# A change to a kernel

A Trainium2 kernel in Tile for eight cores. Each change is traced through the code before it is run; then its result is given, and at the end why.

## The inputs

From the reference program:

~~~python
D_MODEL = 2048
BATCH = 1
SEQ = 128
DEPTH = 1
DEC_BATCH = 1
DEC_SEQ = 512
PAST_LEN = 256
GRID_W = 64
N_HEADS = 16
N_KV_HEADS = 4
HEAD_DIM = 128
Q_GROUP = N_HEADS // N_KV_HEADS
ATTN_WIDTH = N_HEADS * HEAD_DIM
KV_WIDTH = N_KV_HEADS * HEAD_DIM
WINDOW = 128
BLOCK = 128
CONV_WIDTH = D_MODEL // 2
CONV_KERNEL = 31
N_EXPERTS = 16
D_EXPERT = D_MODEL // 2
EC_FACTOR = 2
ROPE_BASE = 10000.0
EPS = 1e-6
N_MOD = 6
NEG = -1e30
SPLITS = (2 * CONV_WIDTH,
          2 * CONV_WIDTH + ATTN_WIDTH,
          2 * CONV_WIDTH + ATTN_WIDTH + KV_WIDTH,
          2 * CONV_WIDTH + ATTN_WIDTH + 2 * KV_WIDTH,
          2 * CONV_WIDTH + ATTN_WIDTH + 2 * KV_WIDTH + D_MODEL)
IN_COLS = 2 * CONV_WIDTH + ATTN_WIDTH + 2 * KV_WIDTH + 2 * D_MODEL
kernel_name = "hybrid_diffusion_conformer_swa_ec_step"
_drawn_inputs = setup_float32
def setup_float32(seed: int = 0) -> dict:
    key = jax.random.key(0)
    ks = jax.random.split(key, 32)
    f32 = jnp.float32
    nrm = lambda k, shp, s: jax.random.normal(k, shp, f32) * s
    D = D_MODEL
    return {
        "x_prompt": nrm(ks[0], (BATCH, SEQ, D), 1.0),
        "x_sample": nrm(ks[1], (DEC_BATCH, DEC_SEQ, D), 1.0),
        "c": nrm(ks[2], (DEC_BATCH, D), 1.0),
        "cache_k": nrm(ks[3], (DEC_BATCH, DEPTH, PAST_LEN, N_KV_HEADS, HEAD_DIM), 1.0),
        "cache_v": nrm(ks[4], (DEC_BATCH, DEPTH, PAST_LEN, N_KV_HEADS, HEAD_DIM), 1.0),
        "c_ctx": nrm(ks[5], (D,), 1.0),
        "w_ada": nrm(ks[6], (DEPTH, D, N_MOD * D), 0.5 * D ** -0.5),
        "b_ada": nrm(ks[7], (DEPTH, N_MOD * D), 0.01),
        "norm1_g": 1.0 + nrm(ks[8], (DEPTH, D), 0.01),
        "w_in": nrm(ks[9], (DEPTH, D, IN_COLS), D ** -0.5),
        "conv_dw": nrm(ks[10], (DEPTH, CONV_KERNEL, CONV_WIDTH), CONV_KERNEL ** -0.5),
        "conv_dw_b": nrm(ks[11], (DEPTH, CONV_WIDTH), 0.01),
        "conv_ln_g": 1.0 + nrm(ks[12], (DEPTH, CONV_WIDTH), 0.01),
        "conv_ln_b": nrm(ks[13], (DEPTH, CONV_WIDTH), 0.01),
        "w_conv_out": nrm(ks[14], (DEPTH, CONV_WIDTH, D), CONV_WIDTH ** -0.5),
        "attn_sink": nrm(ks[15], (DEPTH, N_HEADS), 0.5),
        "w_attn_out": nrm(ks[16], (DEPTH, ATTN_WIDTH, D), ATTN_WIDTH ** -0.5),
        "w_out": nrm(ks[17], (DEPTH, D, D), D ** -0.5),
        "norm2_g": 1.0 + nrm(ks[18], (DEPTH, D), 0.01),
        "w_router": nrm(ks[19], (DEPTH, D, N_EXPERTS), D ** -0.5),
        "b_router": nrm(ks[20], (DEPTH, N_EXPERTS), 0.01),
        "w_exp_gate": nrm(ks[21], (DEPTH, N_EXPERTS, D, D_EXPERT), D ** -0.5),
        "w_exp_up": nrm(ks[22], (DEPTH, N_EXPERTS, D, D_EXPERT), D ** -0.5),
        "w_exp_down": nrm(ks[23], (DEPTH, N_EXPERTS, D_EXPERT, D), D_EXPERT ** -0.5),
        "final_norm_g": 1.0 + nrm(ks[24], (D,), 0.01),
    }
def setup_float32(seed=0):
    import zlib
    import numpy as np
    out = dict(_drawn_inputs(seed))
    spreads = {}
    factors = {'cache_k': 6.151,
     'cache_v': 5.115,
     'b_ada': 4.327,
     'norm1_g': 5.971,
     'conv_dw_b': 8.0,
     'conv_ln_g': 8.0,
     'conv_ln_b': 8.0,
     'attn_sink': 8.0,
     'norm2_g': 8.0,
     'b_router': 8.0,
     'final_norm_g': 5.661}
    for name, (base, spread) in spreads.items():
        noise = np.random.default_rng([zlib.crc32(name.encode()), seed]).standard_normal(out[name].shape)
        drawn = base * np.exp(spread * noise) if base else spread * noise
        out[name] = __import__('jax').numpy.asarray(drawn.astype(out[name].dtype))
    for name, factor in factors.items():
        out[name] = (out[name] * factor).astype(out[name].dtype)
    return out
def setup_inputs():
    return {k: jnp.asarray(v).astype(jnp.bfloat16) for k, v in setup_float32(0).items()}
~~~

## The kernel

This version passes the check below. Parts that the changes do not touch are left out, as marked.

~~~python
import numpy as np
import ml_dtypes
from concourse import mybir
import concourse.bass as bass
BF = mybir.dt.bfloat16
FH = mybir.dt.float16
F32 = mybir.dt.float32
FR = mybir.dt.float32r
A = mybir.AluOpType
AF = mybir.ActivationFunctionType
AX = mybir.AxisListType
ALL = ("core_a", "core_b", "hbm")
GROUPS = [list(range(8))]
D = 2048
EPS = 1e-6
SCALE = 128 ** -0.5
def input_shard_spec():
    return {
        "cache_k": (None, None, None, ("core_a", "core_b"), None),
        "cache_v": (None, None, None, ("core_a", "core_b"), None),
        "norm1_g": (None, ALL),
        "conv_dw": (None, None, ALL),
        "conv_dw_b": (None, ALL),
        "conv_ln_g": (None, ALL),
        "conv_ln_b": (None, ALL),
        "w_conv_out": (None, None, ALL),
        "attn_sink": (None, ALL),
        "w_attn_out": (None, None, ALL),
        "w_out": (None, None, ALL),
        "norm2_g": (None, ALL),
        "w_router": (None, ALL, None),
        "w_exp_gate": (None, ALL, None, None),
        "w_exp_up": (None, ALL, None, None),
        "w_exp_down": (None, ALL, None, None),
        "final_norm_g": (ALL,),
    }
def _consts():
    d = np.arange(128)
    t = np.arange(512)
    inv = 10000.0 ** (-(np.arange(32, dtype=np.float64)) / 32)
    pos = np.where(d[:, None] < 64, (t // 64)[None, :], (t % 64)[None, :])
    ang = pos * inv[d % 32][:, None]
    rot = np.zeros((128, 128))
    for o in range(128):
        if o % 64 < 32:
            rot[o + 32, o] = -1.0
        else:
            rot[o - 32, o] = 1.0
    ident = np.eye(128)
    r = np.arange(128)
    mask_a = np.where(r[None, :] >= r[:, None], 0.0, -1e30)
    mask_b = np.where(r[None, :] <= r[:, None], 0.0, -1e30)
    base = np.where((np.arange(896)[None, :] - 384) < r[:, None], -1e-30, 0.0)
    cb = np.concatenate([ident, mask_a, mask_b, base, rot], axis=1).astype(ml_dtypes.bfloat16)
    sel = np.zeros((128, 256))
    for j in range(3):
        for c in range(4):
            sel[32 * j + c, (c % 2) * 128:(c % 2 + 1) * 128] = 1.0
    cf = np.concatenate([ident, np.tile(np.arange(64.0), (128, 1)), sel], axis=1).astype(np.float32)
    cs = np.concatenate([np.cos(ang), np.sin(ang)], axis=1).astype(np.float32)
    return cb, cf, cs
def kernel(tc, ins, outs):
    nc = tc.nc
    pid = nc.partition_id()
    cb_np, cf_np, cs_np = _consts()
# ... lines 66 to 68 left out
    V, S, G, PE = nc.vector, nc.scalar, nc.gpsimd, nc.tensor
    with tc.sbuf_pool(name="sb", bufs=1) as sb, tc.sbuf_pool(name="mp", bufs=1) as mp, \
            tc.psum_pool(name="pb", bufs=3) as pbig, tc.psum_pool(name="psm", bufs=2) as psml:
        OA, OB, OC, OZ, OG, O1, O2, OR = 0, 20, 40, 52, 62, 77.5, 98, 138
        cur = {}
        def mt(name, shape, dt, off):
            return mp.tile(shape, dt, name=name, offset=int(off * 1024))
        def seq(region, base):
            cur[region] = base
        def mn(region, name, shape, dt):
            n = int(np.prod(shape[1:])) * (2 if dt in (BF, FH) else 4)
            n = (n + 31) // 32 * 32
            t = mp.tile(shape, dt, name=name, offset=int(cur[region] * 1024))
            cur[region] += n / 1024
            return t
        def big(name):
            return pbig.tile([128, 2, 512], F32, name=name, tag="big")
        def flat(t):
            return t[:].rearrange("p a b -> p (a b)")
        def small(name, dt=F32):
            return psml.tile([128, 512 if dt == F32 else 1024], dt, name=name, tag="sm")
        def ag(dst, src, pattern="R p f -> S p R f", **kw):
            return ag2([(dst, src, dict(repeat=pattern))])[0]
        def ag2(items):
            with tc.collective(replica_groups=GROUPS, shared_outs=[d for d, _, _ in items], sems=len(items)) as cc:
                trig = []
                for (d, s_, kw), sem in zip(items, cc.sems):
                    inc = cc.remote_dma_broadcast_einops(d, s_, remote_sem=sem, **kw)
                    trig.append(cc.last_trigger)
                    cc.wait_inc(sem, inc, acquire=[d])
            return trig
        def block(outs_):
            cm = tc.collective(replica_groups=GROUPS, shared_outs=outs_, sems=len(outs_))
            return cm, cm.__enter__()
        def bc(cc, i, dst, src, **kw):
            kw = kw or dict(repeat="R p f -> S p R f")
            inc = cc.remote_dma_broadcast_einops(dst, src, remote_sem=cc.sems[i], **kw)
            t = cc.last_trigger
            cc.wait_inc(cc.sems[i], inc, acquire=[dst])
            return t
        def sync_dep(i, on):
            tc.add_manual_dep(i.ins, on.ins.name,
                              mybir.DependencyInfo(mybir.DependencyClass.Sync, mybir.DependencyReason.DATA), reason="order")
        def after(i, on):
            tc.add_manual_dep(i.ins, on.ins.name,
                              mybir.DependencyInfo(mybir.DependencyClass.NoSync, mybir.DependencyReason.DATA), reason="order")
        wq = []
        fence = [None]
        def wload(out, in_, window=3):
            i = nc.sync.dma_start(out=out, in_=in_)
            if len(wq) >= window:
                sync_dep(i, wq[-window])
            if fence[0] is not None:
                sync_dep(i, fence[0])
            wq.append(i)
        def wload2(v, src):
            h = v.shape[1] // 2
            wload(v[:, 0:h], src[:, 0:h])
            wload(v[:, h:], src[:, h:])
        def wslot(name, off, k=16):
            return mt(name, [128, k, 4096 // k], BF, off)
        cc2 = sb.tile([128, 2, 16], BF, name="cc2")
        S.dma_start(out=cc2[:, 0, :], in_=ins["c"][0].rearrange("(p j) -> p j", j=16))
        S.dma_start(out=cc2[:, 1, :], in_=ins["c_ctx"].rearrange("(p j) -> p j", j=16))
# ... lines 133 to 137 left out
        def xload(t):
            src = ins["x_sample"][0, t * 128:(t + 1) * 128, :] if t < 4 else ins["x_prompt"][0]
            wload(xt[:, t, :], src)
        xload(4)
        cb = sb.tile([128, cb_np.shape[1]], BF, name="cb")
        S.dma_start(out=cb[:, 0:128], in_=cb_d[:, 0:128])
        S.dma_start(out=n1row[:], in_=ins["norm1_g"][:, :])
        def ada(m, off):
            t = wslot(f"wada{m}", off)
            wload2(t, ins["w_ada"][0].rearrange("(p j) n -> p j n", j=16)[:, :, bass.ds(pid * 256 + m * D, 256)])
            return t
        wa = {1: ada(1, O2), 0: ada(0, O2 + 8)}
        for m in range(2):
            nc.sync.dma_start(out=brow[:, m, :], in_=ins["b_ada"][:, bass.ds(pid * 256 + m * D, 256)])
        xload(0)
        xload(1)
        cf = sb.tile([128, cf_np.shape[1]], F32, name="cf")
        ident, mask_a, mask_b, neg_base = cb[:, 0:128], cb[:, 128:256], cb[:, 256:384], cb[:, 384:1280]
        identf, iota, sel = cf[:, 0:128], cf[:, 128:192], cf[:, 192:448]
        identh = sb.tile([128, 128], FH, name="identh")
        V.tensor_copy(identh[:], ident)
        ones = sb.tile([128, 2], BF, name="ones")
        G.memset(ones[:], 1.0)
        bsel = sb.tile([1, 4], BF, name="bsel")
        G.memset(bsel[:], 0.0)
        G.memset(bsel[:, 0:2], 1.0)
        nhalf = sb.tile([128, 5], F32, name="nhalf")
        G.memset(nhalf[:], -0.5)
        th = sb.tile([128, 2, 16], F32, name="th")
        S.activation(th[:], cc2[:], AF.Tanh, scale=0.5)
        V.scalar_tensor_tensor(th[:], th[:], 1.0, cc2[:], A.add, A.mult)
        V.tensor_scalar(th[:], th[:], 0.5, None, A.mult)
        scx = sb.tile([128, 16, 4], FH, name="scx")
        V.tensor_copy(scx[:, :, 0:2].rearrange("p j c -> p c j"), th[:])
        V.tensor_tensor(scx[:, :, 2:4].rearrange("p j c -> p c j"), th[:], scx[:, :, 0:2].rearrange("p j c -> p c j"), A.subtract)
        ss1 = sb.tile([128, 5, 2], F32, name="ss1")
        rs1 = sb.tile([128, 5], F32, name="rs1")
        dg = mt("dg", [128, 6, 128], FH, OG + 12)
        def x_stats(t):
            ja = mt("junk", [128, 1024], BF, OB + (t % 2) * 4)
            jb = mt("junk", [128, 1024], BF, OB + (t % 2) * 4 + 2)
            S.activation(ja[:], xt[:, t, 0:1024], AF.Square, accum_out=ss1[:, t, 0:1])
            V.scalar_tensor_tensor(jb[:], xt[:, t, 1024:D], 1.0, xt[:, t, 1024:D], A.mult, A.mult, accum_out=ss1[:, t, 1:2])
            V.tensor_tensor(rs1[:, t:t + 1], ss1[:, t, 0:1], ss1[:, t, 1:2], A.add)
            V.tensor_scalar(rs1[:, t:t + 1], rs1[:, t:t + 1], 1.0 / D, EPS, A.mult, A.add)
            G.tensor_tensor(rs1[:, t:t + 1], rs1[:, t:t + 1], nhalf[:, 0:1], A.pow)
            V.tensor_scalar(dg[:, t, :], ident, rs1[:, t:t + 1], None, A.mult)
            if t == 4:
                V.scalar_tensor_tensor(dg[:, 5, :], ident, rs1[:, 4:5], dg[:, 4, :], A.mult, A.subtract)
        for t in xorder[:3]:
            x_stats(t)
        def mod_cols(ps, c0, m, h):
            for j in range(16):
                PE.matmul(ps[:, c0:c0 + 4], wa[m][:, j, h * 128:(h + 1) * 128], scx[:, j, :], start=j == 0, stop=False)
            b_ = brow[:, m] if m < 2 else brow2[:, m - 2]
            PE.matmul(ps[:, c0:c0 + 4], b_[:, h * 128:(h + 1) * 128], bsel[:], start=False, stop=True)
        psm = small("psm")
# ... lines 195 to 199 left out
        mc = sb.tile([128, 18], F32, name="mc")
        V.tensor_copy(mc[:], psm[:, 0:18])
        mcv = mc[:, 0:16].rearrange("p (m h l c) -> p m h l c", m=2, h=2, l=2)
        mod_mine = sb.tile([128, 2, 2, 2], F32, name="mod_mine")
        mt1 = sb.tile([128, 2, 2], F32, name="mt1")
# ... lines 205 to 208 left out
        mod_all = sb.tile([128, 8, 8], F32, name="mod_all")
# ... lines 210 to 213 left out
        wi = ins["w_in"][0].rearrange("(k p) n -> p k n", p=128)
        kva = mt("w_kva", [128, 2, 16, 128], BF, OR)
        w_kv, w_a = kva[:, 0], kva[:, 1]
        wload(w_kv, wi[:, :, bass.ds((pid % 2) * 512 + (pid // 2) * 128 + 4096, 128)])
        w_q = wslot("w_q", OR + 8)
        wload2(w_q, wi[:, :, bass.ds(pid * 256 + 2048, 256)])
        cs = mt("cs", [128, 2, 512], F32, O2 + 34)
        wload(cs[:].rearrange("p a b -> p (a b)"), cs_d[:, :])
        nc.sync.dma_start(out=cb[:, 128:], in_=cb_d[:, 128:])
        rot = sb.tile([128, 128], FR, name="rot")
        cw = sb.tile([34, 128], BF, name="cw")
        for i_, (lo, hi, nm) in enumerate(((0, 31, "conv_dw"), (31, 32, "conv_dw_b"), (32, 33, "conv_ln_g"), (33, 34, "conv_ln_b"))):
            nc.sync.dma_start(out=cw[lo:hi, :], in_=ins[nm][0] if i_ == 0 else ins[nm][:, :])
        w_gt = mt("w_gt", [128, 16, 128], BF, OR + 16)
        wload(w_gt, wi[:, :, bass.ds(pid * 128 + 1024, 128)])
        wload(w_a, wi[:, :, bass.ds(pid * 128, 128)])
        ck = sb.tile([128, 2, 128], BF, name="ck")
        nc.sync.dma_start(out=ck[:], in_=ins["cache_k"][0, 0, :, 0, :].rearrange("(b p) d -> p b d", p=128))
        cv = sb.tile([128, 2, 128], BF, name="cv")
        nc.sync.dma_start(out=cv[:], in_=ins["cache_v"][0, 0, :, 0, :].rearrange("(b p) d -> p b d", p=128))
        sink = sb.tile([128, 2], BF, name="sink")
        nc.sync.dma_start(out=sink[:], in_=ins["attn_sink"][:, :].to_broadcast([128, 2]))
        nc.sync.dma_start(out=cf[:], in_=cf_d[:, :])
        for m in range(2, 6):
            nc.sync.dma_start(out=brow2[:, m - 2, :], in_=ins["b_ada"][:, bass.ds(pid * 256 + m * D, 256)])
        w_ga = wslot("w_ga", OR + 24)
        wload2(w_ga, wi[:, :, bass.ds(pid * 256 + 5120, 256)])
        w_gb = wslot("w_gb", OR + 32)
        wload2(w_gb, wi[:, :, bass.ds(pid * 256 + 7168, 256)])
        for t in xorder[3:]:
            x_stats(t)
        hT = mt("hT", [128, 16, 640], FH, OB)
        hlo = mt("hlo", [128, 16, 128], FH, O1 + 16)
        hp = mt("hp", [128, 16, 128], F32, OG)
        for g in range(4):
# ... lines 249 to 260 left out
        for i in range(16):
# ... lines 262 to 266 left out
            if i % 8 in (1, 4, 6):
                V.tensor_scalar(hT[:, i, 0:512], ps[:, 0, :], s1, sh1, A.mult, A.add)
            else:
                S.activation(hT[:, i, 0:512], ps[:, 0, :], AF.Identity, bias=sh1, scale=s1)
        wa[2] = ada(2, OA)
        wa[3] = ada(3, OA + 8)
        w_co = mt("w_co", [128, 8, 256], BF, OR + 20)
        wload(w_co, ins["w_conv_out"][0].rearrange("(k p) n -> p k n", p=128))
        n2b = sb.tile([128, 256], BF, name="n2b")
        nc.sync.dma_start(out=n2b[:], in_=ins["norm2_g"][:, :].to_broadcast([128, 256]))
        fgb = sb.tile([128, 256], BF, name="fgb")
        nc.sync.dma_start(out=fgb[:], in_=ins["final_norm_g"][:].unsqueeze(0).to_broadcast([128, 256]))
        brb = sb.tile([128, 16], BF, name="brb")
        nc.sync.dma_start(out=brb[:], in_=ins["b_router"][:, :].to_broadcast([128, 16]))
        wrb = sb.tile([128, 2, 16], BF, name="wrb")
        nc.sync.dma_start(out=wrb[:], in_=ins["w_router"][0].rearrange("(h p) e -> p h e", p=128))
        wr = sb.tile([128, 2, 16], FR, name="wr")
        xs = sb.tile([128, 5, 256], BF, name="xs")
        nc.sync.dma_start(out=xs[:, 0:4, :], in_=ins["x_sample"][0].rearrange("(t p) d -> p t d", p=128)[:, :, bass.ds(pid * 256, 256)])
        nc.sync.dma_start(out=xs[:, 4, :], in_=ins["x_prompt"][0][:, bass.ds(pid * 256, 256)])
        def proj(w, c, name, lo=False):
            ps = big(name)
            for k in range(16):
                wt = w[:, k, c * 128:(c + 1) * 128]
                PE.matmul(ps[:, 0, :], wt, hT[:, k, 0:512], start=k == 0, stop=k == 15)
                PE.matmul(ps[:, 1, 0:128], wt, hT[:, k, 512:640], start=k == 0, stop=k == 15 and not lo)
                if lo:
                    PE.matmul(ps[:, 1, 0:128], wt, hlo[:, k, :], start=False, stop=k == 15)
            return flat(ps)[:, 0:640]
        V.tensor_copy(rot[:], cb[:, 1280:1408])
        kv_mine = mt("kv_mine", [128, 768], FH, OG + 13.5)
        ps = proj(w_kv, 0, "ps_kv", True)
        V.tensor_copy(kv_mine[:, 0:640], ps)
        V.tensor_tensor(kv_mine[:, 640:768], ps[:, 512:640], kv_mine[:, 512:640], A.subtract)
        kv_all = mt("kv_all", [128, 8, 768], FH, OC)
        ag(kv_all[:], kv_mine[:])
        seq("2", O2)
# ... lines 304 to 310 left out
        kp = mn("2", "kp", [128, 128], F32)
        kvsel = mn("2", "kvsel", [128, 2, 768], FH)
        vt = mn("2", "vt", [128, 5, 128], FH)
        ckT = mn("2", "ckT", [128, 256], FR)
        assert cur["2"] <= O2 + 24
        def rope(dst, raw, name, n):
            ps = small(name)
            PE.matmul(ps[:], rot[:], raw, start=True, stop=True)
            t2 = mt("rope_t", [128, 512], F32, rt_off)
            t1 = mt("rope_u", [128, 512], F32, rt_off + 2)
            V.tensor_tensor(t2[:], ps[:], cs[:, 1], A.mult)
            V.tensor_tensor(t1[:], raw, cs[:, 0], A.mult)
            V.tensor_tensor(dst, t1[:], t2[:], A.add)
        for h in range(2):
            ps = proj(w_q, h, f"ps_q{h}", True)
            S.copy(qf[:, h, :], ps[:, 0:512])
            S.copy(qp[:, h, :], ps[:, 512:640])
            rope(qr[:, h, :], qf[:, h, :], f"ps_rq{h}", h)
        w_ao = wslot("w_ao", OR + 8)
        wload2(w_ao, ins["w_attn_out"][0].rearrange("(k p) n -> p k n", p=128))
        sinkf = sb.tile([128, 2], F32, name="sinkf")
# ... lines 332 to 340 left out
        V.tensor_tensor(kp[:], kvsel[:, 0, 512:640], kvsel[:, 0, 640:768], A.add)
        ps = small("ps_vt", FH)
        for t in range(5):
            PE.transpose(ps[:, t * 128:(t + 1) * 128], kvsel[:, 1, t * 128:(t + 1) * 128], identh[:])
        V.tensor_copy(vt[:].rearrange("p a b -> p (a b)"), ps[:, 0:640])
        stk = mt("stk", [128, 2, 4, 128], BF, O1 + 16)
        ps = small("ps_sk", FH)
        for r in range(8):
            PE.transpose(ps[:, r * 128:(r + 1) * 128], kv_all[:, r, 512:640], identh[:])
        V.tensor_copy(stk[:].rearrange("p a g d -> p g a d"), ps[:].rearrange("p (g a d) -> p g a d", a=2, d=128))
        nc.sync.dma_start(out=outs[2][0, 0], in_=stk[:, 0])
        nc.sync.dma_start(out=outs[3][0, 0], in_=stk[:, 1])
        rows = sb.tile([128, 3, 2, 256], F32, name="rows")
        mcol = sb.tile([128, 4, 2, 2], F32, name="mcol")
        def mod_second(m):
            ps = small("ps_m")
            for h in range(2):
                mod_cols(ps, h * 4, m, h)
            m8 = sb.tile([128, 8], F32, name="m8", tag="m8", bufs=2)
            V.tensor_copy(m8[:], ps[:, 0:8])
            v = m8[:].rearrange("p (h l c) -> p h l c", h=2, l=2)
            V.tensor_tensor(mcol[:, m - 2], v[:, :, 0], v[:, :, 1], A.add)
        def mod_rows(q, m):
# ... lines 364 to 372 left out
            elif q == 1:
                for c in range(2):
                    V.scalar_tensor_tensor(rows[:, 1, c, :], pv[:, c, :], 1.0, n2b[:], A.add, A.mult)
            else:
                V.tensor_copy(rows[:, 2], pv)
        def mod_second_a():
            mod_rows(0, 2)
            mod_second(3)
            wa[4] = ada(4, OA)
            wa[5] = ada(5, OA + 8)
# ... lines 383 to 385 left out
        cwc = sb.tile([128, 34], F32, name="cwc")
        V.tensor_copy(cwc[:, 31:32], ps_cw[:, 31:32])
        for lo, hi in ((0, 31), (32, 34)):
            V.tensor_scalar(cwc[:, lo:hi], ps_cw[:, lo:hi], 0.5, None, A.mult)
        seq("1", O1)
        diag = mn("1", "diag", [128, 31, 128], BF)
        for k in range(31):
            V.tensor_scalar(diag[:, k, :], ident, cwc[:, k:k + 1], None, A.mult)
        zpad = mn("1", "zpad", [128, 700], FH)
        G.memset(zpad[:], 0.0)
        tg = mn("1", "tg", [128, 640], FH)
        zc = mn("1", "zc", [128, 640], F32)
        zch = mn("1", "zch", [128, 640], FH)
        zs_off = cur["1"]
        zsq = mn("1", "zsq", [128, 640], FH)
        zn = mn("1", "zn", [128, 640], F32)
        tz = mn("1", "tz", [128, 640], F32)
        assert cur["1"] <= O2, cur
        ps_gt = proj(w_gt, 0, "ps_gt")
        S.activation(tg[:], ps_gt, AF.Tanh, scale=0.5)
        ps_a = proj(w_a, 0, "ps_a")
        V.scalar_tensor_tensor(zpad[:, 15:527], tg[:, 0:512], 1.0, ps_a[:, 0:512], A.add, A.mult)
# ... lines 408 to 414 left out
        S.activation(zc[:], flat(ps_cv)[:, 0:640], AF.Identity, bias=cwc[:, 31:32])
        S.activation(zsq[:], zc[:], AF.Square)
        V.tensor_copy(zch[:], zc[:])
        ps_st = small("ps_st")
# ... lines 419 to 421 left out
        st_mine = sb.tile([128, 10], F32, name="st_mine")
        V.tensor_copy(st_mine[:], ps_st[:, 0:10])
        st_all = sb.tile([128, 8, 10], F32, name="st_all")
        zs_all = mt("zs_all", [128, 8, 640], FH, OZ)
        cm0, cc0 = block([st_all[:], zs_all[:]])
        bc(cc0, 0, st_all[:], st_mine[:])
        slots = [O2 + 24, OC, OA, OA + 8, O2 + 32, OR, OR + 24, O2 + 8, O2 + 16, OR + 32, OR + 16, OR + 8, O1, O1 + 8, O2,
                 O2 + 24, OC, OA, OA + 8, 24, 32, O2 + 32, OR + 24, O2 + 8]
        trig = {}
        src = []
        for e in range(2):
            for f4 in range(2):
                for nm in ("gate", "up"):
                    for q in range(2):
                        c0 = (f4 * 2 + q) * 256
                        src.append((f"we_{nm}{e}{f4}{q}", 16, ins["w_exp_" + nm][0, e].rearrange("(k p) n -> p k n", p=128)[:, :, c0:c0 + 256]))
        for n in range(4):
            for e in range(2):
                src.append((f"wd{e}{n}", 8, ins["w_exp_down"][0, e].rearrange("(k p) n -> p k n", p=128)[:, :, n * 512:(n + 1) * 512]))
        wp = {}
        def prefetch(upto):
            while len(wp) < upto:
                name, k, ap = src[len(wp)]
                t = mt(name, [128, k, 4096 // k], BF, slots[len(wp)])
                fence[0] = trig.get("h") if len(wp) >= 12 else trig.get("comb1") if len(wp) >= 8 else None
                wp[len(wp)] = t
                wload2(t, ap)
            fence[0] = None
        def piece(idx):
            prefetch(idx + 1)
            return wp[idx]
        prefetch(6)
        seq("g", OG)
        tga = mn("g", "tga", [128, 2, 640], FH)
        tgb = mn("g", "tgb", [128, 2, 640], FH)
        attm = mn("g", "attm", [128, 2, 640], FH)
        comb = mn("g", "comb", [128, 2, 640], FH)
        ccv = mn("g", "ccv", [128, 2, 640], F32)
        def gate_steps():
            for w, dst, nm in ((w_ga, tga, "ga"), (w_gb, tgb, "gb")):
                for c in range(2):
                    ps = big(f"ps_{nm}{c}")
                    for k in range(16):
                        wt = w[:, k, c * 128:(c + 1) * 128]
                        PE.matmul(ps[:, 0, :], wt, hT[:, k, 0:512], start=k == 0, stop=k == 15)
                        filled[0] = PE.matmul(ps[:, 1, 0:128], wt, hT[:, k, 512:640], start=k == 0, stop=k == 15)
                        yield
                    S.activation(dst[:, c, :], flat(ps)[:, 0:640], AF.Tanh, scale=0.5)
        filled = [None]
        gs = gate_steps()
        def filler(n):
            for _ in range(n):
                next(gs, None)
        def blk(j):
            return ([b for b in (j - 1, j, j + 1) if 0 <= b < 4], 2) if j < 4 else ([4], 0)
        def att_scores(n_, h, j):
            blocks, nctx = blk(j)
            nl = len(blocks)
            W = (nl + nctx) * 128
            w0 = 512 - nl * 128
            P = mt("P", [128, 640], FH, Poff + 1.25 * (n_ % 2))
            mx = sb.tile([128, 4], F32, name="mx", tag="mx", bufs=2)
            den = sb.tile([128, 2], F32, name="den", tag="den", bufs=2)
            sf = flat(big("ps_s"))
            if j < 4:
# ... lines 487 to 492 left out
                PE.matmul(sf[:, 512:768], qr[:, h, j * 128:(j + 1) * 128], ckT[:], start=True, stop=True)
            else:
                PE.matmul(sf[:, w0:512], qp[:, h, :], kp[:], start=True, stop=True)
            V.reduce_max(mx[:, 0:1], sf[:, w0:w0 + W], axis=AX.X)
            V.tensor_scalar(mx[:, 1:2], mx[:, 0:1], SCALE, sinkf[:, h:h + 1], A.mult, A.max)
            V.tensor_scalar(mx[:, 2:3], mx[:, 1:2], -1.0, None, A.mult)
            S.activation(P[:, 0:W], sf[:, w0:w0 + W], AF.Exp, bias=mx[:, 2:3], scale=SCALE, accum_out=den[:, 0:1])
            S.activation(den[:, 1:2], sinkf[:, h:h + 1], AF.Exp, bias=mx[:, 2:3])
            V.tensor_tensor(den[:, 0:1], den[:, 0:1], den[:, 1:2], A.add)
# ... lines 502 to 504 left out
        def att_out(n_, h, j, P, W):
            blocks, nctx = blk(j)
            nl, nck = len(blocks), W // 128
            PT = mt("PT", [128, 5, 128], FH, Poff + 2.5 + 1.25 * (n_ % 2))
            ps = small("ps_pt", FH)
            for c in range(nck):
                PE.transpose(ps[:, c * 128:(c + 1) * 128], P[:, c * 128:(c + 1) * 128], identh[:])
            (V.tensor_copy if n_ % 2 else S.copy)(PT[:, 0:nck, :].rearrange("p c q -> p (c q)"), ps[:, 0:W])
            po = small("ps_av")
            for c in range(nck):
                v_c = vt[:, blocks[c], :] if c < nl else cv[:, c - nl, :]
                PE.matmul(po[:, 0:128], v_c, PT[:, c, :], start=c == 0, stop=c == nck - 1)
            S.copy(attm[:, h, j * 128:(j + 1) * 128], po[:, 0:128])
        def conv_norm():
            stt = sb.tile([128, 10], F32, name="stt")
            V.tensor_reduce(stt[:], st_all[:].rearrange("p r f -> p f r"), AX.X, A.add)
            V.tensor_scalar(stt[:], stt[:], 1.0 / 1024, None, A.mult)
            var = sb.tile([128, 5], F32, name="var")
            V.tensor_tensor(var[:], stt[:, 0:5], stt[:, 0:5], A.mult)
            V.tensor_tensor(var[:], stt[:, 5:10], var[:], A.subtract)
            lnab = sb.tile([128, 2, 5], F32, name="lnab")
            V.tensor_scalar(var[:], var[:], 0.0, EPS, A.max, A.add)
            G.tensor_tensor(lnab[:, 0, :], var[:], nhalf[:], A.pow)
            V.scalar_tensor_tensor(lnab[:, 1, :], stt[:, 0:5], -1.0, lnab[:, 0, :], A.mult, A.mult)
            yield
            for q in range(2):
                ps = big("ps_ln")
                for t in range(5):
                    i_ = PE.transpose(flat(ps)[:, t * 128:(t + 1) * 128], lnab[:, q, t:t + 1].to_broadcast([128, 128]), identf)
                    after(i_, filled[0])
                V.tensor_tensor(zn[:], (zn if q else zc)[:], flat(ps)[:, 0:640], A.add if q else A.mult)
            V.tensor_scalar(zn[:], zn[:], cwc[:, 32:33], cwc[:, 33:34], A.mult, A.add)
            S.activation(tz[:], zn[:], AF.Tanh)
            zs = mt("zs", [128, 640], FH, zs_off)
            V.scalar_tensor_tensor(zs[:], tz[:], 1.0, zn[:], A.add, A.mult)
            bc(cc0, 1, zs_all[:], zs[:])
            cm0.__exit__(None, None, None)
        att_all = [mt(f"att_all{h}", [128, 8, 640], FH, O1 + 10 * h) for h in range(2)]
        order = [(h, j) for h in range(2) for j in (0, 1, 2, 3, 4)]
        prev = None
        for n_, (h, j) in enumerate(order):
            cur_ = (n_, h, j) + att_scores(n_, h, j)
            filler(7)
            if prev is not None:
                att_out(*prev)
                if prev[0] == 4:
                    bc(cc1, 0, att_all[0][:], attm[:, 0, :])
            if n_ == 1:
                cn = conv_norm()
                next(cn)
            if n_ == 3:
                next(cn, None)
                cm1, cc1 = block([att_all[0][:], att_all[1][:]])
            prev = cur_
        filler(3)
        att_out(*prev)
        bc(cc1, 1, att_all[1][:], attm[:, 1, :])
        cm1.__exit__(None, None, None)
        filler(1000)
# ... lines 564 to 567 left out
        sh2r = sb.tile([128, 4, 128], FR, name="sh2r")
        V.tensor_copy(sh2r[:], sh2f.unsqueeze(2).to_broadcast([128, 4, 128]))
        V.tensor_copy(wr[:], wrb[:])
        for c in range(2):
# ... lines 572 to 575 left out
            V.scalar_tensor_tensor(ccv[:, c, :], tga[:, c, :], 1.0, flat(ps)[:, 0:640], A.add, A.mult)
        comb_all = [mt(f"comb_all{c}", [128, 8, 640], FH, OB + 10 * c) for c in range(2)]
        rt_all = mt("rt_all", [128, 8, 121], F32, OA + 16)
        GT_all = mt("GT_all", [128, 8, 640], BF, OZ)
        cm2, cc2_ = block([comb_all[0][:], comb_all[1][:]])
        ps_ao = [big("ps_ao0"), big("ps_ao1")]
        lastao = [None]
        def ao(c, par):
            ps = ps_ao[c]
            prev_mm = lastao[0]
            for r_ in range(8):
                wt = w_ao[:, 2 * r_ + par, c * 128:(c + 1) * 128]
                i_ = PE.matmul(ps[:, 0, :], wt, att_all[par][:, r_, 0:512], start=r_ == 0 and par == 0, stop=r_ == 7 and par == 1)
                if prev_mm is not None:
                    after(i_, prev_mm)
                lastao[0] = PE.matmul(ps[:, 1, 0:128], wt, att_all[par][:, r_, 512:640], start=r_ == 0 and par == 0, stop=r_ == 7 and par == 1)
                after(lastao[0], i_)
        for c in range(2):
# ... lines 594 to 597 left out
            V.tensor_tensor(comb[:, c, :], tmpc[:], ccv[:, c, :], A.add)
            trig[f"comb{c}"] = bc(cc2_, c, comb_all[c][:], comb[:, c, :])
        cm2.__exit__(None, None, None)
        x1 = sb.tile([128, 5, 256], F32, name="x1")
# ... lines 602 to 606 left out
        rt = sb.tile([128, 121], F32, name="rt")
        ps_o = [big(f"ps_o{i}") for i in range(3)]
        def wo(t, par):
            for r_ in range(8):
                PE.matmul(ps_o[t // 2][:, t % 2, 0:256], comb_all[par][:, r_, t * 128:(t + 1) * 128], w_o[:, 2 * r_ + par, :],
                          start=r_ == 0 and par == 0, stop=r_ == 7 and par == 1)
        for t in (4, 0, 1, 2, 3):
            wo(t, 0)
        for t in (4, 0, 1, 2, 3):
# ... lines 616 to 618 left out
            tmp = mt("x1t", [128, 256], F32, OC + 10 + t % 2)
            hf = mt("hf", [128, 256], F32, O1 + 16 + t % 2)
            V.tensor_tensor(tmp[:], ps[:, 0:256], rows[:, 0, c, :], A.mult)
            V.tensor_tensor(x1[:, t, :], tmp[:], xs[:, t, :], A.add)
            V.tensor_tensor(hf[:], x1[:, t, :], rows[:, 1, c, :], A.mult)
            S.copy(h_mine[:, t, :], hf[:])
            jk = mt("jk", [128, 256], F32, O1 + 18 + t % 2)
            S.activation(jk[:], x1[:, t, :], AF.Square, accum_out=rt[:, 80 + t:81 + t])
            ps2 = small("ps_hT")
            for h in range(2):
                PE.transpose(ps2[:, h * 128:(h + 1) * 128], hf[:, h * 128:(h + 1) * 128], identf)
            S.copy(hTm[:, :, t * 128:(t + 1) * 128], ps2[:, 0:256].rearrange("p (h q) -> p h q", h=2))
        h_all = mt("h_all", [128, 8, 1280], BF, OB)
        cm3, cc3 = block([rt_all[:], h_all[:], GT_all[:]])
        ps_lg = small("ps_lg")
        for c in range(2):
# ... lines 635 to 641 left out
        V.tensor_copy(rt[:, 117:121], sh2f)
        bc(cc3, 0, rt_all[:], rt[:])
        trig["h"] = bc(cc3, 1, h_all[:], h_mine[:].rearrange("p t d -> p (t d)"))
        rts = sb.tile([128, 117], F32, name="rts")
        V.tensor_reduce(rts[:], rt_all[:, :, 0:117].rearrange("p r f -> p f r"), AX.X, A.add)
        r2 = sb.tile([128, 5], F32, name="r2")
        V.tensor_scalar(r2[:], rts[:, 80:85], 1.0 / D, EPS, A.mult, A.add)
        G.tensor_tensor(r2[:], r2[:], nhalf[:], A.pow)
        cst = rts[:, 85:117].rearrange("p (c e) -> p c e", c=2)
        V.tensor_tensor(cst, cst, brb[:].unsqueeze(1).to_broadcast([128, 2, 16]), A.add)
        lg = sb.tile([128, 5, 16], F32, name="lg")
# ... lines 653 to 655 left out
        lmx = sb.tile([128, 5], F32, name="lmx")
        V.reduce_max(lmx[:], lg[:], axis=AX.X)
        V.tensor_tensor(lg[:], lg[:], lmx[:].unsqueeze(2).to_broadcast([128, 5, 16]), A.subtract)
        S.activation(lg[:], lg[:], AF.Exp)
        V.tensor_reduce(lmx[:], lg[:], AX.X, A.add)
        V.reciprocal(lmx[:], lmx[:])
        own = sb.tile([128, 5, 2], F32, name="own")
        V.tensor_tensor(own[:], lg[:, :, bass.ds(pid * 2, 2)], lmx[:].unsqueeze(2).to_broadcast([128, 5, 2]), A.mult)
        hgate = sb.tile([128, 5, 2], F32, name="hgate")
        V.tensor_scalar(hgate[:], own[:], 0.5, None, A.mult)
        rank = sb.tile([128, 5, 2], F32, name="rank")
        Er = mt("Er", [128, 4, 2, 64], BF, OC + 8)
        Gm = mt("Gm", [128, 4, 2, 64], BF, OC + 9)
        Erp = sb.tile([128, 2, 16], BF, name="Erp")
        Gp = sb.tile([128, 2, 32], BF, name="Gp")
        G.memset(Gp[:], 0.0)
        sh2v = rt_all[:, :, 117:121].rearrange("p r (h c) -> p r h c", c=2)
        shl = sb.tile([128, 2, 16], F32, name="shl")
# ... lines 674 to 679 left out
        def lat_rank(e):
            for t in range(4):
                jr = mt("jr", [128, 512], BF, O1 + 16 + t % 2)
                V.scalar_tensor_tensor(jr[:], ps_B[e][:], own[:, t, e:e + 1], neg_base[:, 384 - 128 * t:896 - 128 * t], A.subtract, A.is_gt, accum_out=rank[:, t, e:e + 1])
                V.tensor_scalar(Er[:, t, e, :], iota, rank[:, t, e:e + 1], r2[:, t:t + 1], A.is_equal, A.mult)
        last = [None]
        def lat_gather(e):
            pb = big("ps_xe")
            for i in range(16):
                R, h = i // 2, i % 2
                for t in range(4):
                    o = t * 256 + h * 128
                    i_ = PE.matmul(flat(pb)[:, i * 64:(i + 1) * 64], h_all[:, R, o:o + 128], Er[:, t, e, :], start=t == 0, stop=t == 3)
                    if last[0] is not None:
                        after(i_, last[0])
            V.tensor_tensor(xe[:, :, e, 0:64], flat(pb).rearrange("p (i s) -> p i s", i=16),
                            shl[:, 0, :].unsqueeze(2).to_broadcast([128, 16, 64]), A.add)
        def expert_up(e, f4):
            wgt = [piece(e * 8 + f4 * 4 + q) for q in range(4)]
            pss = [small("ps_g"), small("ps_u")]
            for gu in range(2):
                for f in range(4):
                    w = wgt[gu * 2 + f // 2]
                    for k in range(16):
                        last[0] = PE.matmul(pss[gu][:, f * 80:(f + 1) * 80], w[:, k, (f % 2) * 128:(f % 2 + 1) * 128], xe[:, k, e, :], start=k == 0, stop=k == 15)
            tt = mt("tt", [128, 320], F32, O1 + 16 + 1.25 * f4)
            S.activation(tt[:], pss[0][:, 0:320], AF.Tanh, scale=0.5)
            V.scalar_tensor_tensor(tt[:], tt[:], 1.0, pss[0][:, 0:320], A.add, A.mult)
            V.tensor_tensor(hid[:, e, f4 * 4:f4 * 4 + 4, :].rearrange("p a b -> p (a b)"), tt[:], pss[1][:, 0:320], A.mult)
        lat_rank(0)
        ps_Bp = big("ps_Bp")
        for e in range(2):
            PE.transpose(ps_Bp[:, 0, e * 128:(e + 1) * 128], own[:, 4, e:e + 1].to_broadcast([128, 128]), identf)
        for e in range(2):
            jr = mt("jr", [128, 512], BF, O1 + 16 + e)
            V.scalar_tensor_tensor(jr[:, 0:128], ps_Bp[:, 0, e * 128:(e + 1) * 128], own[:, 4, e:e + 1], neg_base[:, 384:512], A.subtract, A.is_gt, accum_out=rank[:, 4, e:e + 1])
            V.tensor_scalar(Erp[:, e, :], iota[:, 0:16], rank[:, 4, e:e + 1], r2[:, 4:5], A.is_equal, A.mult)
        lat_gather(0)
        ps = big("ps_xep")
        for i in range(16):
            R, h = i // 2, i % 2
            o = 4 * 256 + h * 128
            PE.matmul(ps[:, 0, i * 32:(i + 1) * 32], h_all[:, R, o:o + 128], Erp[:].rearrange("p e s -> p (e s)"), start=True, stop=True)
        pv = ps[:, 0, :].rearrange("p (i e s) -> p i e s", i=16, e=2)
        for e in range(2):
            V.tensor_tensor(xe[:, :, e, 64:80], pv[:, :, e, :], shl[:, 1, :].unsqueeze(2).to_broadcast([128, 16, 16]), A.add)
        lat_rank(1)
        expert_up(0, 0)
        lat_gather(1)
        for e in range(2):
            for t in range(4):
                V.tensor_scalar(Gm[:, t, e, :], iota, rank[:, t, e:e + 1], hgate[:, t, e:e + 1], A.is_equal, A.mult)
            V.tensor_scalar(Gp[:, e, 0:16], iota[:, 0:16], rank[:, 4, e:e + 1], hgate[:, 4, e:e + 1], A.is_equal, A.mult)
        GT = sb.tile([128, 640], BF, name="GT")
        G.memset(GT[:, 512:640], 0.0)
        ps = pbig.tile([128, 2, 1024], BF, name="ps_G", tag="big")[:, 0, :]
        for t in range(4):
            PE.transpose(ps[:, t * 128:(t + 1) * 128], Gm[:, t].rearrange("p e s -> p (e s)"), ident)
        PE.transpose(ps[0:64, 512:640], Gp[:].rearrange("p e s -> p (e s)"), ident)
        V.tensor_copy(GT[:, 0:512], ps[:, 0:512])
        V.tensor_copy(GT[0:64, 512:640], ps[0:64, 512:640])
        bc(cc3, 2, GT_all[:], GT[:])
        cm3.__exit__(None, None, None)
        expert_up(0, 1)
        expert_up(1, 0)
        expert_up(1, 1)
        ye = mt("ye", [128, 8, 256], BF, O1)
        yep = mt("yep", [128, 8, 256], BF, O1 + 4)
        ye_r = mt("ye_r", [128, 8, 256], BF, OG)
        yep_r = mt("yep_r", [128, 8, 256], BF, OG + 4)
        ssf_all = sb.tile([128, 8, 5], F32, name="ssf_all")
        y_all = mt("y_all", [128, 5, 8, 256], FH, OR)
        cm4, cc4 = block([ye_r[:], yep_r[0:64], ssf_all[:]] + [y_all[:, t] for t in range(5)])
        G.memset(yep[:], 0.0)
        yef, yepf = ye[:].rearrange("p r d -> p (r d)"), yep[:].rearrange("p r d -> p (r d)")
        for n2 in range(2):
            wd = {}
            for n in (2 * n2, 2 * n2 + 1):
                for e in range(2):
                    wd[e, n] = piece(16 + 2 * n + e)
            def prompt_down():
                ps = small("ps_yp")
                for k in range(8):
                    for q in range(4):
                        e, n = q % 2, 2 * n2 + q // 2
                        PE.matmul(ps[32 * q:32 * q + 16, :], hid[:, e, k, 64:80], wd[e, n][:, k, :], start=k == 0, stop=k == 7, tile_position=(0, 32 * q))
                for q in range(4):
                    e, n = q % 2, 2 * n2 + q // 2
                    (V.tensor_copy if q % 2 else S.copy)(yepf[32 * e:32 * e + 16, n * 512:(n + 1) * 512], ps[32 * q:32 * q + 16, :])
            def lat_down(n):
                ps = small("ps_y")
                for k in range(8):
                    for e in range(2):
                        PE.matmul(ps[64 * e:64 * e + 64, :], hid[:, e, k, 0:64], wd[e, n][:, k, :], start=k == 0, stop=k == 7, tile_position=(0, 64 * e))
                (V.tensor_copy if n % 2 else S.copy)(yef[:, n * 512:(n + 1) * 512], ps[:])
            lat_down(2 * n2)
            if n2 == 0:
                lat_down(1)
            prompt_down()
            if n2 == 1:
                lat_down(3)
        bc(cc4, 1, yep_r[0:64], yep[0:64], rearrange="R P S F -> S P R F")
        bc(cc4, 0, ye_r[:], ye[:], rearrange="R P S F -> S P R F")
        x2 = mt("x2", [128, 5, 256], F32, O1 + 8)
        y = mt("y", [128, 5, 256], FH, O1 + 13)
        ssf = sb.tile([128, 5], F32, name="ssf")
        for t in (4, 0, 1, 2, 3):
            c = t // 4
            ps = small("ps_c")
            for r in range(8):
                if t < 4:
                    PE.matmul(ps[:, 0:256], GT_all[:, r, t * 128:(t + 1) * 128], ye_r[:, r, :], start=r == 0, stop=r == 7)
                else:
                    PE.matmul(ps[:, 0:256], GT_all[0:64, r, 512:640], yep_r[0:64, r, :], start=r == 0, stop=r == 7)
            tmp = mt("x1t", [128, 256], F32, OC + 10 + t % 2)
            V.tensor_tensor(tmp[:], ps[:, 0:256], rows[:, 2, c, :], A.mult)
            V.tensor_tensor(x2[:, t, :], tmp[:], x1[:, t, :], A.add)
            V.tensor_tensor(y[:, t, :], x2[:, t, :], fgb[:], A.mult)
            jk = mt("jk", [128, 256], F32, O1 + 18 + t % 2)
            S.activation(jk[:], x2[:, t, :], AF.Square, accum_out=ssf[:, t:t + 1])
            if t != 3:
                bc(cc4, 3 + t, y_all[:, t], y[:, t, :])
        bc(cc4, 2, ssf_all[:], ssf[:])
        bc(cc4, 6, y_all[:, 3], y[:, 3, :])
        cm4.__exit__(None, None, None)
        rf = sb.tile([128, 5], F32, name="rf")
        V.tensor_reduce(rf[:], ssf_all[:].rearrange("p r f -> p f r"), AX.X, A.add)
        V.tensor_scalar(rf[:], rf[:], 1.0 / D, EPS, A.mult, A.add)
        G.tensor_tensor(rf[:], rf[:], nhalf[:], A.pow)
        yo = mt("yo", [128, 5, D], BF, O2)
        for t in range(5):
            src = y_all[:, t].rearrange("p r d -> p (r d)")
            V.tensor_scalar(yo[:, t, 0:1280], src[:, 0:1280], rf[:, t:t + 1], None, A.mult)
            S.activation(yo[:, t, 1280:], src[:, 1280:], AF.Copy, scale=rf[:, t:t + 1])
            dst = outs[1][0, t * 128:(t + 1) * 128, :] if t < 4 else outs[0][0]
            (nc.sync if t % 2 else S).dma_start(out=dst, in_=yo[:, t, :])
~~~

## The check

Each version is built for the chip and then run in the instruction-level simulator with its race detector on. The run must end, and the outputs must be finite and agree with the reference within bounds. A version can fail by a data race, a semaphore race, a deadlock, NaN or inf, wrong values, a read of memory that it has not written, or a refusal by the build. The simulator fills memory that was never written with NaN and refuses most reads of bytes that still belong to an earlier tile. Tile gives a tile its slot at its first write; tiles of one tag take their slots in the order in which the code first writes them, while other ready work may be reordered; a deadlock over slots is found when the kernel is built.

## Change 1, to the kernel above

~~~diff
--- before.py
+++ after.py
@@ -2,6 +2,8 @@
 import ml_dtypes
 from concourse import mybir
 import concourse.bass as bass
+from concourse.libnrt import PhysicalAddress, get_dma_mask_from_physical, logical_to_physical_core_id
+from concourse.kernels.custom_comms.operand import DstId, remote_transfer
 BF = mybir.dt.bfloat16
 FH = mybir.dt.float16
 F32 = mybir.dt.float32
@@ -747,9 +749,8 @@
         yep = mt("yep", [128, 8, 256], BF, O1 + 4)
         ye_r = mt("ye_r", [128, 8, 256], BF, OG)
         yep_r = mt("yep_r", [128, 8, 256], BF, OG + 4)
-        ssf_all = sb.tile([128, 8, 5], F32, name="ssf_all")
-        y_all = mt("y_all", [128, 5, 8, 256], FH, OR)
-        cm4, cc4 = block([ye_r[:], yep_r[0:64], ssf_all[:]] + [y_all[:, t] for t in range(5)])
+        y_all = [mt(f"y_all{t}", [128, 8, 130], F32, OR + t * 4.0625) for t in range(5)]
+        cm4, cc4 = block([ye_r[:], yep_r[0:64]] + [y_all[t][:] for t in range(5)])
         G.memset(yep[:], 0.0)
         yef, yepf = ye[:].rearrange("p r d -> p (r d)"), yep[:].rearrange("p r d -> p (r d)")
         for n2 in range(2):
@@ -781,9 +782,9 @@
         bc(cc4, 1, yep_r[0:64], yep[0:64], rearrange="R P S F -> S P R F")
         bc(cc4, 0, ye_r[:], ye[:], rearrange="R P S F -> S P R F")
         x2 = mt("x2", [128, 5, 256], F32, O1 + 8)
-        y = mt("y", [128, 5, 256], FH, O1 + 13)
-        ssf = sb.tile([128, 5], F32, name="ssf")
-        for t in (4, 0, 1, 2, 3):
+        y = [mt(f"y{t}", [128, 130], F32, O1 + 13 + 0.53125 * t) for t in range(5)]
+        torder = (4, 0, 1, 2, 3)
+        for t in torder:
             c = t // 4
             ps = small("ps_c")
             for r in range(8):
@@ -794,22 +795,34 @@
             tmp = mt("x1t", [128, 256], F32, OC + 10 + t % 2)
             V.tensor_tensor(tmp[:], ps[:, 0:256], rows[:, 2, c, :], A.mult)
             V.tensor_tensor(x2[:, t, :], tmp[:], x1[:, t, :], A.add)
-            V.tensor_tensor(y[:, t, :], x2[:, t, :], fgb[:], A.mult)
+            V.tensor_tensor(y[t][:, 0:128].bitcast(FH), x2[:, t, :], fgb[:], A.mult)
             jk = mt("jk", [128, 256], F32, O1 + 18 + t % 2)
-            S.activation(jk[:], x2[:, t, :], AF.Square, accum_out=ssf[:, t:t + 1])
-            if t != 3:
-                bc(cc4, 3 + t, y_all[:, t], y[:, t, :])
-        bc(cc4, 2, ssf_all[:], ssf[:])
-        bc(cc4, 6, y_all[:, 3], y[:, 3, :])
+            G.memset(y[t][:, 129:130], 0.0)
+            S.activation(jk[:], x2[:, t, :], AF.Square, accum_out=y[t][:, 128:129])
+        for arm in tc.SwitchCoreId([mybir.EngineType.Pool], n=256):
+            rank = arm.logical % 8
+            to = PhysicalAddress.from_phys(logical_to_physical_core_id(arm.logical - rank, arm.node_id_4 & 1, trn_type="TRN2"))
+            mask = get_dma_mask_from_physical(arm.pa.phys, to.phys)
+            for t in torder:
+                cc4.remote_dma_fused([remote_transfer(
+                    dst_ids=[DstId(rid=to.rid, pnc=to.pnc)], dma_engine_mask=mask, remote_sem=cc4.sems[2 + t].sem,
+                    src=y[t][:], dst=y_all[t][:, rank, :])])
+            if rank == 0:
+                for t in torder:
+                    inc = 0
+                    for q in range(8):
+                        ph = logical_to_physical_core_id(arm.logical + q, arm.node_id_4 & 1, trn_type="TRN2")
+                        inc += bin(get_dma_mask_from_physical(ph, to.phys)).count("1")
+                    cc4.wait_inc(cc4.sems[2 + t], inc, acquire=[y_all[t][:]])
         cm4.__exit__(None, None, None)
         rf = sb.tile([128, 5], F32, name="rf")
-        V.tensor_reduce(rf[:], ssf_all[:].rearrange("p r f -> p f r"), AX.X, A.add)
-        V.tensor_scalar(rf[:], rf[:], 1.0 / D, EPS, A.mult, A.add)
-        G.tensor_tensor(rf[:], rf[:], nhalf[:], A.pow)
         yo = mt("yo", [128, 5, D], BF, O2)
-        for t in range(5):
-            src = y_all[:, t].rearrange("p r d -> p (r d)")
-            V.tensor_scalar(yo[:, t, 0:1280], src[:, 0:1280], rf[:, t:t + 1], None, A.mult)
-            S.activation(yo[:, t, 1280:], src[:, 1280:], AF.Copy, scale=rf[:, t:t + 1])
+        for n_, t in enumerate(torder):
+            V.tensor_reduce(rf[:, t:t + 1], y_all[t][:, :, 128], AX.X, A.add)
+            V.tensor_scalar(rf[:, t:t + 1], rf[:, t:t + 1], 1.0 / D, EPS, A.mult, A.add)
+            G.tensor_tensor(rf[:, t:t + 1], rf[:, t:t + 1], nhalf[:, 0:1], A.pow)
+            src = y_all[t][:].bitcast(FH)[:, :, 0:256]
+            V.tensor_scalar(yo[:, t, 0:1280].rearrange("p (r d) -> p r d", d=256), src[:, 0:5], rf[:, t:t + 1], None, A.mult)
+            S.activation(yo[:, t, 1280:].rearrange("p (r d) -> p r d", d=256), src[:, 5:8], AF.Copy, scale=rf[:, t:t + 1])
             dst = outs[1][0, t * 128:(t + 1) * 128, :] if t < 4 else outs[0][0]
-            (nc.sync if t % 2 else S).dma_start(out=dst, in_=yo[:, t, :])
+            (nc.sync if n_ % 2 else S).dma_start(out=dst, in_=yo[:, t, :])
~~~

### Trace

**Step 1. The hunks, in order.**
- Imports: adds `PhysicalAddress`, `get_dma_mask_from_physical`, `logical_to_physical_core_id`, `DstId` and `remote_transfer`.
- Allocation: `ssf_all` goes. `y_all` becomes five F32 tiles `[128, 8, 130]` at `OR + t * 4.0625`. The `cm4` block now has two plus five shared outputs.
- `y` becomes five F32 tiles `[128, 130]` at `O1 + 13 + 0.53125 * t`, and `ssf` goes.
- Tile loop: the product goes to columns 0:128 viewed as FH, the squared sum to column 128, and a memset fills column 129. The `bc` calls for `y_all` and `ssf_all` go.
- New: a `SwitchCoreId` on Pool with `remote_dma_fused` per tile, and waits under `if rank == 0`.
- Tail: per-tile reduction of `y_all[t][:, :, 128]`, three-dimensional views for the scaling, and output order by `torder`.

**Step 2. Sizes and places.** One `y` tile holds 130 × 4 = 520 bytes, with stride 0.53125 × 1024 = 544 bytes. The last starts at O1 + 15.125 and ends 520 bytes later, near O1 + 15.63. `x2` takes 5 × 1024 bytes from O1 + 8 and ends at O1 + 13. `jk` begins at O1 + 18. No overlap arises.

One `y_all` tile holds 8 × 520 = 4160 bytes = 4.0625 KiB, so five end at OR + 20.3125. The old tile ended at OR + 20. The extra bytes lie in the slot at `OR + 16`, 8 KiB long, which the old tile already crossed. The region is inside storage already used.

**Step 3. Semaphore indices.** `block` uses `sems=len(outs_)`, and the list holds 2 + 5 = 7 entries. `sems[2 + t]` runs from 2 at t = 0 to 6 at t = 4, while the two `ye` transfers use 1 and 0. Each semaphore has one purpose, and the last index is in range.

**Step 4. Do the new operands fit?** `y[t][:, 0:128].bitcast(FH)` gives 256 half-width elements, matching `x2[:, t, :]`. The accumulator output is fp32 `[128, 1]` in SBUF. For the tail, `y_all[t][:].bitcast(FH)` is `[128, 8, 260]`, and `[:, :, 0:256]` drops the four halves of columns 128 and 129. `src[:, 0:5]` matches 1280 = 5 × 256, and `src[:, 5:8]` matches 768 = 3 × 256. The reduction reads `[128, 8]` at step 130 and writes one column of `rf`. Pool touches only SBUF here (`memset`, `pow`), and the Trainium skill bars it only from PSUM. The shapes agree.

**Step 5. Are all source bytes of the send written?** Columns 0:128 come from VectorE, 128 from ScalarE's accumulator and 129 from `G.memset(y[t][:, 129:130], 0.0)`. The transfer takes all of `src=y[t][:]`, so the source is complete on every core.

**Step 6. Do the rebound names break a closure?** `rank = arm.logical % 8` replaces the SBUF tile `rank`, which `lat_rank` reads. Both `lat_rank` calls, the `Gm` loop and the `Gp` code were traced earlier. `src` is likewise rebound after the last `piece(16 + 2 * n + e)`, which reaches index 23, the final entry. Neither rebinding reaches a later use.

**Step 7. Who receives the data?** In each arm `to` is built from `arm.logical - rank`. For logical 0, rank 0, the target is 0. For logical 3, rank 3, the target is 0. For logical 7, rank 7, the target is again 0. Each sends to `dst=y_all[t][:, rank, :]`, so core 0 collects slices 0 to 7 of all five tiles. The destination list has one entry: `dst_ids=[DstId(rid=to.rid, pnc=to.pnc)]`. The removed `bc` used `repeat="R p f -> S p R f"`, whose sender axis appears in every receiver's destination.

**Step 8. Does rank 0 wait for enough?** For q = 0 to 7 the loop adds the mask bits from sender `arm.logical + q` to the target, the same two-argument function each sender uses. The wait names `sems[2 + t]` and acquires `y_all[t][:]`. Whether one fused transfer posts exactly one increment per mask bit is builder behaviour that the Trainium skill does not say for this operation. On the printed lines the sum agrees with the masks, so rank 0's data path is coherent.

**Step 9. What do ranks 1 to 7 read?** The tail stands outside the switch and outside any rank test: `V.tensor_reduce(rf[:, t:t + 1], y_all[t][:, :, 128], AX.X, A.add)`, then both scalings read `src`. Take rank 3 at the first trip, t = 4. It sent its own slice to core 0. No core sent it anything, and it has not even a local copy into its own `y_all4`. The `wait_inc` under `if rank == 0` is not in its arm. Trips t = 0 and t = 3 are the same. So on seven cores all five tiles are read with no writer under that name.

**Step 10. What lies in those bytes?** At OR, `y_all0` and its followers cover bytes last filled by `wload2` for weight tiles: slots 5, 10 and 11 of `slots` are `OR`, `OR + 16` and `OR + 8`. They are an earlier tile's bytes, not virgin memory. The check refuses most reads of bytes that still belong to an earlier tile. Could `shared_outs` count as a write on every core? It declares the receive area, but no printed line puts bytes there on ranks 1 to 7.

**Step 11. If the read were let through.** Column 128 would be two bf16 weights viewed as one fp32 value. A sum of eight such values may be negative, and `G.tensor_tensor(rf..., A.pow)` with exponent −0.5 would then give NaN on those cores. Finite garbage would make wrong output there instead. Both come after the read in step 9.

**Step 12. Could the other cores not matter?** Each core still executes the tail and its output DMAs. Nothing printed restricts the read test to rank 0. A check that looks at core 0 alone, with stale reads elsewhere tolerated, is the only path to a pass.

**Step 13. Remaining places.** The output queue alternation by `n_` only swaps issuing queues, and each DMA depends on its own `yo[:, t, :]`. `rf` columns are written and used per tile, with Tile generating the waits.

**Step 14. Weighing.** Rank 0's layout, counts and waits agree. On ranks 1 to 7 the unconditional read of `y_all` has no writer on any schedule, and its bytes were an earlier weight tile's. That is met before the possible NaN or wrong values. The forecast is a refused read of another tile's data, with some chance that only core 0's result is judged.

Verdict before the run: it reads memory that it has not written, or goes out of bounds (chance of passing: 23 in 100).

### Result

The version read memory that it had not written, or went out of bounds.

~~~text
concourse.bass_interp.WorkerFailure: Worker process crashed during simulation: 2 (exit code 1), 3 (exit code 1), 4 (exit code 1), 5 (exit code 1), 6 (exit code 1), 7 (exit code 1), 8 (exit code 1)
Worker 2 raised RuntimeError: Attempt to read data for sbuf tensor y_all4_2678 (id: 233) accessed memory that's potentially conflicting with
- we_up100_2384 (line 77, id: 217)
(The other workers' errors are in this exception's `raised`, and on stderr.)
~~~

## Trying a fix

Steps 7, 9 and 10 found it: `to` is always core 0, so worker 2's `y_all4_2678` has no writer and its bytes still belong to `we_up100_2384`, slot 10 at `OR + 16`. Every core runs the tail, so the patch gives every core all eight slices and the wait.

~~~diff
--- before.py
+++ after.py
@@ -802,17 +802,16 @@
         for arm in tc.SwitchCoreId([mybir.EngineType.Pool], n=256):
             rank = arm.logical % 8
-            to = PhysicalAddress.from_phys(logical_to_physical_core_id(arm.logical - rank, arm.node_id_4 & 1, trn_type="TRN2"))
-            mask = get_dma_mask_from_physical(arm.pa.phys, to.phys)
+            peers = [PhysicalAddress.from_phys(logical_to_physical_core_id(arm.logical - rank + q, arm.node_id_4 & 1, trn_type="TRN2")) for q in range(8)]
             for t in torder:
-                cc4.remote_dma_fused([remote_transfer(
-                    dst_ids=[DstId(rid=to.rid, pnc=to.pnc)], dma_engine_mask=mask, remote_sem=cc4.sems[2 + t].sem,
-                    src=y[t][:], dst=y_all[t][:, rank, :])])
-            if rank == 0:
-                for t in torder:
-                    inc = 0
-                    for q in range(8):
-                        ph = logical_to_physical_core_id(arm.logical + q, arm.node_id_4 & 1, trn_type="TRN2")
-                        inc += bin(get_dma_mask_from_physical(ph, to.phys)).count("1")
-                    cc4.wait_inc(cc4.sems[2 + t], inc, acquire=[y_all[t][:]])
+                for to in peers:
+                    mask = get_dma_mask_from_physical(arm.pa.phys, to.phys)
+                    cc4.remote_dma_fused([remote_transfer(
+                        dst_ids=[DstId(rid=to.rid, pnc=to.pnc)], dma_engine_mask=mask, remote_sem=cc4.sems[2 + t].sem,
+                        src=y[t][:], dst=y_all[t][:, rank, :])])
+            for t in torder:
+                inc = 0
+                for fr in peers:
+                    inc += bin(get_dma_mask_from_physical(fr.phys, arm.pa.phys)).count("1")
+                cc4.wait_inc(cc4.sems[2 + t], inc, acquire=[y_all[t][:]])
         cm4.__exit__(None, None, None)
         rf = sb.tile([128, 5], F32, name="rf")
~~~

Each core now pushes its slice of every tile to all eight cores, and each core's tail waits for the mask bits of its own eight senders, so no slice of `y_all` stays unwritten. The new risk is 40 sends per arm instead of 5, and masks towards targets other than core 0 whose increments must equal their bit counts. The removal of the crash may also expose a fault on core 0 that it hid. Chance of passing: 57 in 100.

The patched version passed the check.

The run confirms that with all eight cores as targets the refused read is gone, and that the sums of mask bits hold in the simulator for targets other than core 0; the patched version was not run on a chip. The patch cures the fault and keeps the fused payload, the switch and the per-tile waits. It gives up the single destination: 40 sends per arm in place of 5. It does not show whether outputs outside core 0 are compared.

## Why change 1 failed

The rule comes from the check: most reads of bytes that still belong to an earlier tile are refused, here on any of the eight cores. Before the change, `bc` with `repeat="R p f -> S p R f"` pushed each slice to all receivers, and its wait acquired the destination on each core. `cc4.wait_inc` only declares a count and writes nothing. After the switch, a read of `y_all` waits for the largest count over the arms, and the join pads the other arms up to it, so on ranks 1 to 7 that wait ends although no slice has arrived. On a chip (not run) nothing printed would stop the read: seven cores would emit garbage and rank 0 would be untouched.

The trace in hindsight. Step 9 decided it: an unconditional read on seven cores without a writer. Step 10 placed the bytes, and that holds too.

The failing run settles step 10's doubt: `shared_outs` does not count as a write. It also answers part of step 12: stale reads are refused on the other cores too. Whether their outputs are compared stays open, since the patched version gives them the data. Step 11's NaN was not reached. Step 8 rested on unprinted builder behaviour; the patched version's pass supports its count in the simulator, for each core as receiver.

To carry over. When an all-core broadcast becomes a send to one core, check each unconditional later read of the receive buffer on the cores that no longer receive, and whose bytes lie there.
